# A change to a kernel

A Trainium2 kernel in Tile for eight cores. Each change is traced through the code before it is run; then its result is given, and at the end why.

## The inputs

From the reference program:

~~~python
D_MODEL = 1024
BATCH = 1
SEQ = 512
DEPTH = 2
A_HEADS = 4
A_KDIM = 128
A_VDIM = 128
A_CHUNK = 64
B_GROUPS = 4
B_GDIM = 128
B_CHUNK = 128
C_QHEADS = 8
C_KVHEADS = 2
C_HDIM = 64
C_WINDOW = 128
C_BLOCK = 128
ROPE_THETA = 500000.0
ROPE_DIM = C_HDIM // 4
N_BRANCH = 3
D_FF = 4 * D_MODEL
EPS = 1e-6
A_KW = A_HEADS * A_KDIM
A_VW = A_HEADS * A_VDIM
B_W = B_GROUPS * B_GDIM
C_QW = C_QHEADS * C_HDIM
C_KVW = C_KVHEADS * C_HDIM
BRANCH_W = A_VW
SPLIT_SIZES = (A_KW, A_VW, A_KW, A_KW, A_VW, B_W, B_W, C_QW, C_KVW, C_KVW, N_BRANCH * D_MODEL)
D_IN = sum(SPLIT_SIZES)
kernel_name = 'hybrid_hgrn2_gmlp_swa_encoder'
_drawn_inputs = setup_float32
def setup_float32(seed: int = 0) -> dict:
    key = jax.random.key(0)
    ks = jax.random.split(key, 14)
    f32 = jnp.float32
    def nrm(k, shape, scale):
        return jax.random.normal(k, shape, f32) * scale
    return {
        'x': nrm(ks[0], (BATCH, SEQ, D_MODEL), 1.0),
        'w_in': nrm(ks[1], (DEPTH, D_MODEL, D_IN), D_MODEL ** -0.5),
        'ln1': 1.0 + nrm(ks[2], (DEPTH, D_MODEL), 0.02),
        'lb_logits': nrm(ks[3], (DEPTH, 2, A_KW), 0.5),
        'a_norm': 1.0 + nrm(ks[4], (DEPTH, A_VDIM), 0.02),
        'w_s': nrm(ks[5], (DEPTH, B_GROUPS, B_CHUNK, B_CHUNK), B_CHUNK ** -0.5),
        'b_s': 1.0 + nrm(ks[6], (DEPTH, B_GROUPS, B_CHUNK), 0.1),
        'sink': nrm(ks[7], (DEPTH, C_QHEADS), 0.5),
        'w_br': nrm(ks[8], (DEPTH, N_BRANCH, BRANCH_W, D_MODEL), BRANCH_W ** -0.5),
        'w_out': nrm(ks[9], (DEPTH, D_MODEL, D_MODEL), D_MODEL ** -0.5),
        'ln2': 1.0 + nrm(ks[10], (DEPTH, D_MODEL), 0.02),
        'w_up': nrm(ks[11], (DEPTH, D_MODEL, D_FF), D_MODEL ** -0.5),
        'w_down': nrm(ks[12], (DEPTH, D_FF, D_MODEL), D_FF ** -0.5),
        'final_norm': 1.0 + nrm(ks[13], (D_MODEL,), 0.02),
    }
def setup_float32(seed=0):
    import zlib
    import numpy as np
    out = dict(_drawn_inputs(seed))
    spreads = {}
    factors = {}
    for name, (base, spread) in spreads.items():
        noise = np.random.default_rng([zlib.crc32(name.encode()), seed]).standard_normal(out[name].shape)
        drawn = base * np.exp(spread * noise) if base else spread * noise
        out[name] = jnp.asarray(drawn.astype(out[name].dtype))
    for name, factor in factors.items():
        out[name] = (out[name] * factor).astype(out[name].dtype)
    return out
def setup_inputs():
    return {k: jnp.asarray(v).astype(jnp.bfloat16) for k, v in setup_float32(0).items()}
~~~

## The kernel

This version passes the check below.

~~~python
import ml_dtypes
import numpy as np
from concourse import bass, mybir
A = mybir.AluOpType
F = mybir.ActivationFunctionType
X = mybir.AxisListType.X
BF = mybir.dt.bfloat16
F32 = mybir.dt.float32
U16 = mybir.dt.uint16
I32 = mybir.dt.int32
GROUPS = [list(range(8))]
EPS = 1e-6
ALL = ("core_a", "core_b", "hbm")
LNEXP = "natural_log_exp_and_others"
def input_shard_spec():
    return {
        "lb_logits": (None, None, ALL),
        "w_s": (None, ("core_a", "core_b"), None, None),
        "b_s": (None, ("core_a", "core_b"), None),
        "sink": (None, ALL),
        "w_up": (None, None, ALL),
        "w_down": (None, ALL, None),
    }
def _constants():
    i = np.arange(128)
    ident = np.eye(128)
    perm = np.zeros((128, 128))
    for base in (0, 64):
        for t in range(8):
            perm[base + t, base + 8 + t] = 1.0
            perm[base + 8 + t, base + t] = 1.0
    ones = np.ones((128, 128))
    r, c = i[:, None], i[None, :]
    neg = -1e30
    mask_prev = np.where(c < r, neg, 0.0)
    mask_next = np.where(c > r, neg, 0.0)
    same64, same32 = (r // 64) == (c // 64), (r // 32) == (c // 32)
    first_r, first_c = r % 32 < 16, (c // 32) % 2 == 0
    mid_f = 1.0 * (same32 & (r <= c)) - 1.0 * (same32 & first_r)
    mid_b = 1.0 * (same32 & (r >= c)) - 1.0 * (same32 & ~first_r)
    to_end_f, to_end_b = same64 & (r > c), same64 & (r < c)
    cum_f, cum_b = same64 & (r <= c), same64 & (r >= c)
    half_f = same32 & np.where(first_c, r > c, r <= c)
    half_b = same32 & np.where(first_c, r >= c, r < c)
    total = (r // 64) == np.array([0, 1, 1, 0])[None, :]
    packed = np.concatenate([ident, ones, perm, mask_prev, mask_next, mid_f, mid_b, to_end_f, to_end_b, cum_f, cum_b, half_f, half_b, total], axis=1)
    s, t = (i % 64)[:, None], (np.arange(256) % 64)[None, :]
    near = (s // 32) == (t // 32)
    diag = np.concatenate([near & (s <= t), near & (s >= t)], axis=1).astype(np.uint16)
    pos = np.arange(512, dtype=np.float64)
    inv = 500000.0 ** (-np.arange(8) * (2.0 / 16))
    ang = (pos[None, :].astype(np.float32) * inv[:, None].astype(np.float32)).astype(np.float64)
    cos = np.ones((128, 512))
    sin = np.zeros((128, 512))
    for base in (0, 64):
        cos[base : base + 8] = np.cos(ang)
        cos[base + 8 : base + 16] = np.cos(ang)
        sin[base : base + 8] = -np.sin(ang)
        sin[base + 8 : base + 16] = np.sin(ang)
    rope = np.concatenate([cos, sin], axis=1).astype(np.float32)
    return packed.astype(ml_dtypes.bfloat16), diag, rope
def kernel(tc, ins, outs):
    nc = tc.nc
    V, S, T, G = nc.vector, nc.scalar, nc.tensor, nc.gpsimd
    packed, diag, rope = _constants()
    c_packed = nc.inline_tensor(packed, name="c_packed")
    c_diag = nc.inline_tensor(diag, name="c_diag")
    c_rope = nc.inline_tensor(rope, name="c_rope")
    pid = nc.partition_id()
    par = (pid % 2) * 64
    with (
        tc.sbuf_pool(name="const", bufs=1) as cp,
        tc.sbuf_pool(name="weights", bufs=1) as wp,
        tc.sbuf_pool(name="work", bufs=1) as sp,
        tc.psum_pool(name="psum", bufs=1) as pp,
    ):
        def psum(name, main=False):
            return pp.tile([128, 512], F32, name=name, tag="main" if main else "side", bufs=5 if main else 3)
        def psum_bf(name, main=False):
            return pp.tile([128, 1024], BF, name=name, tag="main" if main else "side", bufs=5 if main else 3)
        def mm(out, lhsT, rhs, first, last, **kw):
            return T.matmul(out, lhsT=lhsT, rhs=rhs, start=first, stop=last, skip_group_check=True, **kw)
        def busy(n, src=None):
            p = psum("busy")
            for _ in range(n):
                mm(p[:], ident, xnow[0][:, 0, :] if src is None else src, True, True)
        xnow = [None]
        def bc(ap, n):
            return ap.unsqueeze(2).broadcast_to([ap.shape[0], ap.shape[1], n])
        SYNC = mybir.DependencyInfo(mybir.DependencyClass.Sync, mybir.DependencyReason.DATA)
        def after(inst, *earlier):
            for one in earlier:
                if one is not None:
                    tc.add_manual_dep(inst.ins, one.ins.name, SYNC, reason="pace")
            return inst
        def ld(out, in_, *earlier):
            return after(nc.sync.dma_start(out=out, in_=in_), *earlier)
        class Chain:
            def __init__(self, depth):
                self.depth, self.done, self.todo = depth, [], []
            def add(self, out, in_):
                self.todo.append((out, in_))
            def pump(self, n=None, anchor=None):
                n = len(self.todo) if n is None else n
                for _ in range(min(n, len(self.todo))):
                    prev = self.done[-self.depth] if len(self.done) >= self.depth else None
                    self.done.append(ld(*self.todo.pop(0), prev, anchor))
        x = ins["x"][0]
        NC = 13 * 128 + 4
        cst = cp.tile([128, NC], BF, name="cst")
        xo = sp.tile([64, 1024], BF, name="xo", tag="pr")
        ld(xo[:], x[bass.ds(pid * 64, 64), :])
        ld(cst[:, 0:256], c_packed[:, 0:256])
        ident, ones, perm = cst[:, 0:128], cst[:, 128:256], cst[:, 256:384]
        m_prev, m_next = cst[:, 384:512], cst[:, 512:640]
        MX, MY, MU, MW = [[cst[:, 640 + 256 * n + 128 * d : 768 + 256 * n + 128 * d] for d in range(2)] for n in range(4)]
        MT = [cst[:, 1664 + 2 * d : 1666 + 2 * d] for d in range(2)]
        rows0 = cp.tile([16, 128], BF, name="rows0")
        ld(rows0[:], ins["ln1"][:, :].rearrange("l (k p) -> (l k) p", p=128))
        NR = 30
        rows = cp.tile([NR, 128], BF, name="rows")
        ld(rows[0:16, :], ins["ln2"][:, :].rearrange("l (k p) -> (l k) p", p=128))
        ld(rows[16:24, :], ins["final_norm"][:].rearrange("(k p) -> k p", p=128))
        ld(rows[24:26, :], ins["lb_logits"][:, :, :].rearrange("j d k -> j (d k)"))
        ld(rows[26:28, :], ins["b_s"][:, :, :].rearrange("l g q -> (l g) q"))
        ld(rows[28:30, :], ins["a_norm"][:, :])
        sinks = cp.tile([128, 2], BF, name="sinks")
        w_in = [ins["w_in"][l].rearrange("(k p) n -> p k n", p=128) for l in range(2)]
        W = []
        for l in range(2):
            W.append(
                dict(
                    f=wp.tile([128, 8, 128], BF, name=f"wf{l}", tag="wf"),
                    q=wp.tile([128, 8, 128], BF, name=f"wq{l}", tag="wq"),
                    tm=wp.tile([128, 8, 320], BF, name=f"wtm{l}", tag="wtm"),
                    c=wp.tile([128, 8, 128], BF, name=f"wc{l}", tag="wc"),
                    gz=wp.tile([128, 8, 384], BF, name=f"wgz{l}", tag="wgz"),
                    g=wp.tile([128, 8, 512], BF, name=f"wg{l}", tag="wg"),
                    br=wp.tile([128, 12, 1024], BF, name=f"wbr{l}", tag="wbr"),
                    o=wp.tile([128, 8, 1024], BF, name=f"wo{l}", tag="wo"),
                    up=wp.tile([128, 8, 512], BF, name=f"wup{l}", tag="wup"),
                    dn=wp.tile([128, 4, 1024], BF, name=f"wdn{l}", tag="wdn"),
                    ws=wp.tile([128, 128], BF, name=f"wws{l}"),
                )
            )
        def in_parts(l):
            w, src = W[l], w_in[l]
            h, kv, p64 = (pid // 2) * 128, (pid // 4) * 64, pid * 64
            def part(dst, off, n):
                return dst, src[:, :, bass.ds(off, n)]
            return dict(
                f=[part(w["f"][:, :, 0:64], 1024 + p64, 64), part(w["f"][:, :, 64:128], 1536 + p64, 64)],
                c=[part(w["c"][:, :, 0:64], 3584 + p64, 64), part(w["c"][:, :, 64:128], 4096 + kv, 64)],
                tm=[
                    part(w["tm"][:, :, 0:128], 512 + h, 128),
                    part(w["tm"][:, :, 128:192], 3072 + p64, 64),
                    part(w["tm"][:, :, 192:256], 4224 + kv, 64),
                    part(w["tm"][:, :, 256:320], 2560 + p64, 64),
                ],
                q=[part(w["q"][:, :, 64 * d : 64 * d + 64], p64, 64) for d in range(2)],
                gz=[(w["gz"][:, :, 128 * b : 128 * b + 128], src[:, :, bass.ds(4352 + 1024 * b + pid * 128, 128)]) for b in (0, 2, 1)],
                g=[(w["g"][:, k : k + 2, :], src[:, k : k + 2, 2048:2560]) for k in range(0, 8, 2)],
            )
        def br_parts(l):
            src = ins["w_br"][l].rearrange("b (k p) n -> p (b k) n", p=128)
            return [(W[l]["br"][:, k, :], src[:, k, :]) for b in (2, 1, 0) for k in range(4 * b, 4 * b + 4)]
        def o_parts(l):
            src = ins["w_out"][l].rearrange("(k p) n -> p k n", p=128)
            return [(W[l]["o"][:, k, :], src[:, k, :]) for k in range(8)]
        def up_parts(l):
            src = ins["w_up"][l].rearrange("(k p) n -> p k n", p=128)
            return [(W[l]["up"][:, k : k + 2, :], src[:, k : k + 2, :]) for k in range(0, 8, 2)]
        def dn_parts(l):
            src = ins["w_down"][l].rearrange("(k p) n -> p k n", p=128)
            return [(W[l]["dn"][:, k, :], src[:, k, :]) for k in range(4)]
        S.preload_act_table_set(LNEXP)
        parts = in_parts(0)
        for one in parts["f"] + parts["tm"][0:2]:
            nc.scalar.dma_start(out=one[0], in_=one[1])
        for l in range(2):
            ld(sinks[:, l : l + 1], ins["sink"][l, :].unsqueeze(0).broadcast_to([128, 1]))
        rp = cp.tile([128, 1024], F32, name="rp")
        G.memset(rp[:, 0:512], 1.0)
        G.memset(rp[:, 512:1024], 0.0)
        for lo in (0, 64):
            ld(rp[lo : lo + 16, :], c_rope[lo : lo + 16, :])
        def zeros(name, shape):
            o = cp.tile(shape, BF, name=name)
            G.memset(o[:], 0.0)
            return o
        zz = zeros("zz", [128, 128])
        ycp = zeros("ycp", [128, 4, 128])
        ybp = zeros("ybp", [128, 4, 128])
        st = zeros("st", [128, 8, 128])
        qo, ko = zeros("qo", [128, 512]), zeros("ko", [128, 512])
        qz = [zeros("qzf", [128, 512]), zeros("qzb", [128, 512])]
        atd = [zeros("atf", [128, 256]), zeros("atb", [128, 256])]
        onef = cp.tile([128, 128], F32, name="onef")
        G.memset(onef[:], 1.0)
        E_ = mybir.EngineType
        fixed = tc.manual_schedule(engines={E_.PE, E_.Activation, E_.DVE, E_.Pool})
        fixed.__enter__()
        eps = cp.tile([128, 2], F32, name="eps")
        V.memset(eps[:, 0:1], EPS)
        V.memset(eps[:, 1:2], 40.0)
        forty = eps[:, 1:2]
        def rstd_exp(out, ss, scale, p=128):
            S.activation(out=out, in_=ss, func=F.Ln, scale=scale, bias=eps[0:p, 0:1])
            return S.activation(out=out, in_=out, func=F.Exp, scale=-0.5)
        xT = sp.tile([128, 8, 64], F32, name="xT0", tag="xT", bufs=2)
        tx = psum_bf("xot", True)
        for k in range(8):
            T.transpose(tx[:, 64 * k : 64 * k + 64], xo[:, 128 * k : 128 * k + 128], ident[0:64, 0:64])
        xin = tx[:, 0:512].rearrange("p (k f) -> p k f", k=8)
        vec = cp.tile([128, 46], F32, name="vec")
        t = psum_bf("rowt")
        T.transpose(t[:, 0:16], rows0[:], ident[0:16, 0:16])
        V.tensor_copy(vec[:, 0:16], t[:, 0:16])
        lnw = vec[:, 0:40].rearrange("p (w k) -> p w k", k=8)
        class Spread:
            def __init__(self, name, which, pieces):
                self.which, self.n, self.sent, self.added = which, 8 // pieces, 0, 0
                self.xn = sp.tile([128, 8, 512], BF, name="xn_" + name, tag="xn")
                self.rsx = sp.tile([128, 8, 65], F32, name="rsb_" + name, tag="rsb")
                self.rsb = self.rsx[:, :, 0:64]
                self.xw = sp.tile([128, 8, 64], BF, name="xw_" + name, tag="xw")
                self.sq = sp.tile([128, 8, 64], BF, name="sq_" + name, tag="sq")
                self.rs = sp.tile([128, 65], F32, name="rs_" + name, tag="rs")
                self.outs = [self.xn[:], self.rsx[:]]
            def cols(self, c):
                return slice(self.n * c, self.n * c + self.n)
            def piece(self, cc, sem, x_):
                sl = self.cols(self.sent)
                V.tensor_tensor(out=self.xw[:, sl], in0=x_[:, sl], in1=bc(lnw[:, self.which, sl], 64), op=A.mult)
                dst = self.xn[:, sl]
                n = cc.remote_dma_broadcast_einops(dst.rearrange("p k (r f) -> p k r f", r=8), self.xw[:, sl], remote_sem=sem, repeat="R p k f -> S p k R f")
                cc.wait_inc(sem, n, acquire=[dst])
                S.activation(out=self.sq[:, sl], in_=x_[:, sl], func=F.Square)
                self.sent += 1
            def add(self):
                if self.added == 0:
                    self.ss = psum("ss_spread")
                sl = self.cols(self.added)
                for k in range(sl.start, sl.stop):
                    mm(self.ss[:, 0:64], ones, self.sq[:, k, :], k == 0, k == 7)
                    for d in range(2):
                        mm(self.ss[64 * d : 64 * d + 64, 64:65], self.sq[:, k, :], ones[:, 0:1], False, k == 7)
                self.added += 1
            def scale(self, cc, sem):
                self.made = rstd_exp(self.rs[:], self.ss[:, 0:65], 1.0 / 1024)
                n = cc.remote_dma_broadcast_einops(self.rsx[:], self.rs[:], remote_sem=sem, repeat="R p f -> S p R f")
                cc.wait_inc(sem, n, acquire=[self.rsx[:]])
        sent = Spread("l0", 0, 2)
        with tc.collective(replica_groups=GROUPS, shared_outs=sent.outs, sems=3) as cc:
            for c in range(2):
                sent.piece(cc, cc.sems[c], xin)
                sent.add()
            sent.scale(cc, cc.sems[2])
        V.tensor_copy(xT[:], xin)
        t = psum_bf("rowt2")
        T.transpose(t[:, 0:NR], rows[:], ident[0:NR, 0:NR])
        V.tensor_copy(vec[:, 16:46], t[:, 0:NR])
        early = Chain(3)
        for one in parts["tm"][2:] + parts["q"]:
            early.add(*one)
        early.pump(anchor=sent.made)
        ld(cst[:, 256:NC], c_packed[:, 256:NC])
        for one in parts["c"]:
            early.add(*one)
        early.pump()
        m_diag = cp.tile([128, 512], U16, name="m_diag")
        ld(m_diag[:], c_diag[:, :])
        for one in parts["gz"]:
            early.add(*one)
        early.pump()
        for l in range(2):
            ld(W[l]["ws"][:], ins["w_s"][l, 0])
        early.depth = 3
        for one in parts["g"] + br_parts(0) + o_parts(0) + up_parts(0) + dn_parts(0):
            early.add(*one)
        early.pump()
        loads = early
        sm = cp.tile([128, 16], F32, name="sm")
        V.tensor_copy(sm[:, 0:2], sinks[:])
        V.tensor_scalar(out=sm[:, 2:4], in0=sm[:, 0:2], scalar1=-1.0, scalar2=None, op0=A.mult)
        lb, noml = sm[:, 4:5], sm[:, 6:7]
        V.tensor_tensor(out=lb, in0=vec[:, 40:41], in1=vec[:, 41:42], op=A.subtract)
        V.tensor_scalar(out=lb, in0=lb, scalar1=80.0, scalar2=None, op0=A.min)
        S.activation(out=lb, in_=lb, func=F.Exp)
        V.tensor_scalar(out=lb, in0=lb, scalar1=1.0, scalar2=None, op0=A.add)
        V.reciprocal(out=lb, in_=lb)
        V.tensor_scalar(out=noml, in0=lb, scalar1=1.0, scalar2=None, op0=A.subtract)
        def first_z(l, sent, c):
            w, xn = W[l], sent.xn
            if c == 0:
                sent.pz, sent.pq = psum("pz", True), psum("pq", True)
                mm(sent.pz[:], zz[0:1, :], ycp[0:1].rearrange("p i c -> p (i c)"), True, False)
            for i in range(4):
                for k in (2 * c, 2 * c + 1):
                    mm(sent.pz[:, 128 * i : 128 * i + 128], xn[:, k, 128 * i : 128 * i + 128], w["f"][:, k, :], False, k == 7)
        def first_q(l, sent, c):
            for k in (2 * c, 2 * c + 1):
                mm(sent.pq[:], W[l]["q"][:, k, :], sent.xn[:, k, :], k == 0, k == 7)
        def layer(l, sent, xT, lbB=None):
            nonlocal parts
            w = W[l]
            bs, sink, nsink, anorm = vec[:, 42 + l : 43 + l], sm[:, l : l + 1], sm[:, 2 + l : 3 + l], vec[:, 44 + l : 45 + l]
            xn, rsb, rs = sent.xn, sent.rsb, sent.rs[:, 0:64]
            xnow[0] = xn
            def f32t(name, tag=None):
                return sp.tile([128, 512], F32, name=name, tag=tag or name)
            def bft(name):
                return sp.tile([128, 512], BF, name=name)
            def quarters(ap):
                return ap.rearrange("p (i c) -> p i c", i=4)
            v8 = lambda ap: ap.rearrange("p (s f) -> p s f", s=8)
            def cols(wt, p, k0=0, k1=8):
                for k in range(k0, k1):
                    mm(p[:], wt[:, k, :], xn[:, k, :], k == 0, k == 7)
            yA = sp.tile([128, 8, 64], BF, name="yA")
            yB = sp.tile([128, 8, 64], BF, name="yB")
            yC = sp.tile([128, 8, 64], BF, name="yC")
            tg = sp.tile([128, 3, 8, 64], BF, name="tg")
            stat = sp.tile([128, 8], F32, name="stat")
            stats = sp.tile([128, 8, 8], F32, name="stats")
            rC = sp.tile([128, 8, 64], BF, name="rC")
            rG = sp.tile([128, 3, 8, 64], BF, name="rG")
            rB = sp.tile([128, 8, 64], BF, name="rB")
            rA = sp.tile([128, 8, 64], BF, name="rA")
            for c in range(2 * l, 4):
                first_z(l, sent, c)
            for c in range(2, 4 * l):
                first_q(l, sent, c)
            pz, pq = sent.pz, sent.pq
            rsT = sp.tile([128, 4], F32, name="rsT")
            for j in range(2):
                V.tensor_copy(rsT[64 * j : 64 * j + 64, :], sent.rsx[64 * j : 64 * j + 64, j::2, 64])
            qb = bft("qb")
            def q_out():
                S.activation(out=qb[:], in_=pq[:], func=F.Copy, scale=noml if l else -1.0)
            block = tc.collective(replica_groups=GROUPS, shared_outs=[stats[:], rC[:], rG[:], rB[:], rA[:]], sems=7)
            cc = block.__enter__()
            def a2a(dst, src, k):
                n = cc.remote_dma_broadcast_einops(dst, src, remote_sem=cc.sems[k], rearrange="R p S f -> S p R f")
                cc.wait_inc(cc.sems[k], n, acquire=[dst])
            tms = sp.tile([128, 4, 320], BF, name="tms")
            ptm = {}
            def token_major(i, lo=0, hi=320):
                p = ptm[i] = psum("ptm", bool(l) and i == 3)
                for k in range(8):
                    mm(p[:, lo:hi], xn[:, k, 128 * i : 128 * i + 128], w["tm"][:, k, lo:hi], k == 0, k == 7)
            def token_out(i, lo=0, hi=320):
                if (l and i >= 2) or (lo and i < 2):
                    V.tensor_scalar(out=tms[:, i, lo:hi], in0=ptm[i][:, lo:hi], scalar1=rsT[:, i : i + 1], scalar2=None, op0=A.mult)
                    return
                S.activation(out=tms[:, i, lo:hi], in_=ptm[i][:, lo:hi], func=F.Copy, scale=rsT[:, i : i + 1])
            cut_ = 192 if l == 0 else 320
            vA = tms[:, :, 0:128]
            token_major(0, 0, cut_)
            token_major(1, 0, cut_)
            token_major(2, 0, cut_)
            zc = bft("zc")
            cosr, sinr = f32t("cosr"), f32t("sinr")
            G.tensor_tensor(out=v8(cosr[:]), in0=rp[:, 0:512].rearrange("p (s f) -> p s f", s=8), in1=rsb, op=A.mult)
            G.tensor_tensor(out=v8(sinr[:]), in0=rp[:, 512:1024].rearrange("p (s f) -> p s f", s=8), in1=rsb, op=A.mult)
            e, L1 = f32t("e"), f32t("L1")
            L1b = sp.tile([128, 4, 128], BF, name="L1b")
            for i in range(4):
                sl = slice(128 * i, 128 * i + 128)
                V.tensor_scalar(out=e[:, sl], in0=pz[:, sl], scalar1=rsT[:, i : i + 1], scalar2=-40.0, op0=A.mult, op1=A.max)
            for h in range(2):
                sl = slice(256 * h, 256 * h + 256)
                S.activation(out=e[:, sl], in_=e[:, sl], func=F.Exp, scale=-1.0)
                l1b = L1b[:, 2 * h : 2 * h + 2, :]
                l1 = L1[:, sl].rearrange("p (i c) -> p i c", i=2)
                if l == 0:
                    S.activation(out=L1[:, sl], in_=e[:, sl], func=F.Ln, bias=1.0)
                    V.tensor_copy(l1b, l1)
                else:
                    le = sp.tile([128, 2, 128], F32, name="le", bufs=2)
                    V.tensor_tensor(out=le[:], in0=e[:, sl].rearrange("p (i c) -> p i c", i=2), in1=lbB[:].unsqueeze(1).broadcast_to([128, 2, 128]), op=A.mult)
                    S.activation(out=L1[:, sl], in_=e[:, sl], func=F.Ln, bias=1.0)
                    S.activation(out=le[:], in_=le[:], func=F.Ln, bias=1.0)
                    V.tensor_tensor(out=l1b, in0=l1, in1=le[:], op=A.subtract)
            rr = f32t("rr")
            S.activation(out=rr[:], in_=L1[:], func=F.Exp, scale=-1.0)
            token_out(0, 0, cut_)
            if l:
                q_out()
            kkT = bft("kkT")
            V.tensor_scalar(out=kkT[:], in0=rr[:], scalar1=1.0, scalar2=None, op0=A.subtract)
            def sums(M, name):
                p = psum(name, True)
                for i in range(4):
                    for d in range(2):
                        mm(p[64 * d : 64 * d + 64, 128 * i : 128 * i + 128], L1b[:, i, 64 * d : 64 * d + 64], M[d], True, True)
                return p
            pX = sums(MX, "pX")
            pY = psum("pY", True)
            for d in range(2):
                mm(quarters(pY[:])[:, :, 64 * d : 64 * d + 64], MY[d], L1b[:, :, 64 * d : 64 * d + 64], True, True)
            pD = psum("pD")
            for i in range(4):
                for d in range(2):
                    n = 6 - 2 * i if d else 2 * i
                    mm(pD[64 * d : 64 * d + 64, n : n + 2], L1b[:, i, 64 * d : 64 * d + 64], MT[d], True, True)
            xx = f32t("xx")
            V.tensor_scalar(out=xx[:], in0=pX[:], scalar1=80.0, scalar2=-80.0, op0=A.min, op1=A.max)
            if not l:
                token_out(1, 0, cut_)
            E2T = bft("E2T")
            S.activation(out=E2T[:], in_=pY[:], func=F.Exp, scale=-1.0)
            if l:
                token_out(1)
            if l:
                token_major(3)
            pk = psum_bf("pk", True)
            for i in range(4):
                T.transpose(pk[:, 128 * i : 128 * i + 128], kkT[:, 128 * i : 128 * i + 128], ident)
            if not l:
                token_major(3, 0, cut_)
                token_out(2, 0, cut_)
            ksT = bft("ksT")
            V.tensor_tensor(out=ksT[:], in0=kkT[:], in1=E2T[:], op=A.mult)
            if l:
                token_out(2)
                token_out(3)
            Ek, Ed, Wx, E1 = bft("Ek"), bft("Ed"), bft("Wx"), bft("E1")
            pW = sums(MW, "pW")
            S.activation(out=Ek[:], in_=xx[:], func=F.Exp)
            if not l:
                token_out(3, 0, cut_)
            dec = sp.tile([128, 8], F32, name="dec")
            S.activation(out=dec[:], in_=pD[:, 0:8], func=F.Exp, scale=-1.0)
            pS = [psum("pS0", True), psum("pS1", True)]
            def step(n):
                return pS[n % 2][:, 128 * (n // 2) : 128 * (n // 2) + 128]
            for n in range(7):
                for d in range(2):
                    i, j = divmod(7 - n if d else n, 2)
                    tk = slice(64 * j, 64 * j + 64)
                    mm(step(n)[64 * d : 64 * d + 64, :], ksT[tk, 128 * i + 64 * d : 128 * i + 64 * d + 64], vA[tk, i, :], True, True)
            S.activation(out=Wx[:], in_=pW[:], func=F.Exp, scale=-1.0)
            S.copy(st[:, 1, :], step(0))
            if l == 0:
                cols(w["q"], pq)
                q_out()
            S.activation(out=Ed[:], in_=xx[:], func=F.Exp, scale=-1.0)
            pU = sums(MU, "pU")
            S.activation(out=E1[:], in_=pU[:], func=F.Exp, scale=-1.0)
            pc = psum("pc")
            cols(w["c"], pc)
            t1, t2 = bft("t1"), bft("t2")
            av, au = tms[:, :, 128:192], tms[:, :, 256:320]
            gt = sp.tile([128, 4, 64], F32, name="gt")
            G.tensor_tensor(out=gt[:], in0=av, in1=av, op=A.mult)
            C1 = 0.044715 * 1.5957691216057308
            us = sp.tile([128, 2, 256], F32, name="us", tag="rr")
            gut = us[:, 0].rearrange("p (i c) -> p i c", i=4)
            gub = sp.tile([128, 2, 4, 64], F32, name="gub")
            gv, gu = gub[:, 0], gub[:, 1]
            kd, qd = bft("kd"), bft("qd")
            def chain(n):
                V.scalar_tensor_tensor(out=st[:, n + 1, :], in0=st[:, n, :], scalar=dec[:, n : n + 1], in1=step(n), op0=A.mult, op1=A.add)
            def half(ap, d, h):
                return ap[64 * d : 64 * d + 64, 0:512].rearrange("p (b h t) -> p b h t", h=2, t=32)[:, :, h, :]
            V.tensor_tensor(out=kd[:], in0=pk[:, 0:512], in1=Ek[:], op=A.mult)
            for d in range(2):
                V.tensor_tensor(out=half(ko, d, d), in0=half(pk, d, d), in1=half(Wx, d, d), op=A.mult)
            steps = iter(range(1, 7))
            def chain_on(now):
                if now:
                    chain(next(steps))
            for n in range(1 if l else 6):
                chain_on(True)
            for d in range(2):
                V.tensor_tensor(out=half(qo, d, 1 - d), in0=half(qb, d, 1 - d), in1=half(Wx, d, 1 - d), op=A.mult)
                chain_on(l)
            V.tensor_tensor(out=qd[:], in0=qb[:], in1=Ed[:], op=A.mult)
            chain_on(l)
            V.scalar_tensor_tensor(out=gt[:], in0=gt[:], scalar=1.0 / 0.044715, in1=av, op0=A.add, op1=A.mult)
            S.activation(out=gt[:], in_=gt[:], func=F.Exp, scale=-C1)
            chain_on(l)
            V.tensor_tensor(out=qz[0][0:64, :], in0=qb[0:64, :], in1=E1[0:64, :], op=A.mult)
            G.tensor_tensor(out=qz[1][64:128, :], in0=qb[64:128, :], in1=E1[64:128, :], op=A.mult)
            chain_on(l)
            assert next(steps, None) is None
            pO = psum("pO", True)
            for b in range(8):
                i, j = b // 2, b % 2
                mm(pO[64 * j : 64 * j + 64, 64 * i : 64 * i + 64], ko[:, 64 * b : 64 * b + 64], qo[:, 64 * b : 64 * b + 64], True, True)
            pd = [psum("pdf", True), psum("pdb", True)]
            for b in range(8):
                i, j = b // 2, b % 2
                for d in range(2):
                    ft = slice(64 * d, 64 * d + 64)
                    mm(pd[d][64 * j : 64 * j + 64, 64 * i : 64 * i + 64], kd[ft, 64 * b : 64 * b + 64], qd[ft, 64 * b : 64 * b + 64], True, True)
            poA = [psum("poA0", True), psum("poA1", True)]
            for p in poA:
                mm(p[:, 0:256], zz[0:1, :], ycp[0:1].rearrange("p i c -> p (i c)")[:, 0:256], True, False)
            S.copy(out=zc[:], in_=pc[:])
            ato = sp.tile([128, 256], BF, name="ato")
            S.copy(out=ato[:], in_=pO[:, 0:256])
            pgz, gx = {}, {}
            def gate_mm(b, k0, k1):
                if k0 == 0:
                    pgz[b] = psum("pgz")
                cols(w["gz"][:, :, 128 * b : 128 * b + 128], pgz[b], k0, k1)
            psw = psum("psw")
            mm(psw[:], perm, zc[:], True, True)
            G.tensor_tensor(out=t1[:], in0=zc[:], in1=cosr[:], op=A.mult)
            def o_part(b, lhsT, rhs, last):
                mm(poA[b % 2][:, 64 * (b // 2) : 64 * (b // 2) + 64], lhsT, rhs, False, last)
            for n in range(1, 8):
                for d in range(2):
                    b = 7 - n if d else n
                    o_part(b, st[:, n, :], qz[d][:, 64 * b : 64 * b + 64], False)
            sqv = sp.tile([128, 4, 64], F32, name="sqv")
            qh = sp.tile([64, 512], BF, name="qh")
            kh = sp.tile([64, 512], BF, name="kh")
            V.tensor_scalar(out=gt[:], in0=gt[:], scalar1=1e18, scalar2=None, op0=A.min)
            S.activation(out=gt[:], in_=gt[:], func=F.Ln, bias=1.0)
            S.activation(out=gt[:], in_=gt[:], func=F.Exp, scale=-1.0)
            G.tensor_tensor(out=gv, in0=gt[:], in1=av, op=A.mult)
            for d in range(2):
                V.copy_predicated(atd[d][:], m_diag[:, 256 * d : 256 * d + 256], pd[d][:, 0:256])
            V.tensor_tensor(out=t2[:], in0=psw[:], in1=sinr[:], op=A.mult)
            V.tensor_tensor(out=qh[:], in0=t1[0:64, :], in1=t2[0:64, :], op=A.add)
            V.tensor_tensor(out=kh[:], in0=t1[64:128, :], in1=t2[64:128, :], op=A.add)
            for b in range(8):
                i, j = b // 2, b % 2
                tk = slice(64 * j, 64 * j + 64)
                for at in (ato, atd[0], atd[1]):
                    o_part(b, vA[tk, i, :], at[tk, 64 * i : 64 * i + 64], at is atd[1])
            gate_mm(0, 0, 3)
            for j in range(2):
                V.tensor_tensor(
                    out=yA[:].rearrange("p (i j) f -> p i j f", j=2)[:, :, j, :],
                    in0=quarters(poA[j][:, 0:256]),
                    in1=rsb.rearrange("p (i j) f -> p i j f", j=2)[:, :, j, :],
                    op=A.mult,
                )
            a2a(rA[:], yA[:], 4)
            mx = sp.tile([128, 24], F32, name="mx")
            pr = sp.tile([128, 4, 384], BF, name="pr", tag="pr")
            pT = sp.tile([128, 4, 384], BF, name="pT")
            V.tensor_scalar(out=mx[:, 16:20], in0=rsT[:], scalar1=0.125, scalar2=None, op0=A.mult)
            V.tensor_scalar(out=mx[:, 20:24], in0=rsT[:], scalar1=-0.125, scalar2=None, op0=A.mult)
            spans = [(max(0, n - 1), min(3, n + 1) + 1) for n in range(4)]
            psc = {}
            for n, (lo, hi) in enumerate(spans):
                p = psc[n] = psum("psc", True)
                nk = (hi - lo) * 128
                mm(p[:, 0:nk], qh[:, 128 * n : 128 * n + 128], kh[:, 128 * lo : 128 * hi], True, False)
                if n > 0:
                    mm(p[:, 0:128], ident, m_prev, False, n == 3)
                if n < 3:
                    mm(p[:, nk - 128 : nk], ident, m_next, False, True)
            def own_gate():
                pg = psum("pg", True)
                for h in range(4):
                    for k in range(8):
                        mm(pg[:, 64 * h : 64 * h + 64], w["g"][:, k, 128 * h : 128 * h + 128], sent.xw[:, k, :], k == 0, k == 7)
                return pg
            def gate_in(b):
                gx[b] = sp.tile([128, 512], F32, name="gtmp", bufs=2)
                V.tensor_tensor(out=v8(gx[b][:]), in0=v8(pgz[b][:]), in1=rsb, op=A.mult)
            def gate_out(b):
                S.activation(out=tg[:, b], in_=v8(gx[b][:]), func=F.Tanh, scale=0.5)
            def gate_send(*which):
                for b in which:
                    a2a(rG[:, b], tg[:, b], (2, 5, 6)[b])
            def soft(n0):
                two = slice(n0, n0 + 2)
                for n in (n0, n0 + 1):
                    V.reduce_max(out=mx[:, n : n + 1], in_=psc[n][:, 0 : (spans[n][1] - spans[n][0]) * 128], axis=X)
                V.tensor_tensor(out=mx[:, 4 + n0 : 6 + n0], in0=mx[:, two], in1=mx[:, 20 + n0 : 22 + n0], op=A.mult)
                V.tensor_scalar(out=mx[:, 4 + n0 : 6 + n0], in0=mx[:, 4 + n0 : 6 + n0], scalar1=nsink, scalar2=None, op0=A.min)
                for n in (n0, n0 + 1):
                    nk = (spans[n][1] - spans[n][0]) * 128
                    S.activation(out=pr[:, n, 0:nk], in_=psc[n][:, 0:nk], func=F.Exp, scale=mx[:, 16 + n : 17 + n], bias=mx[:, 4 + n : 5 + n], accum_out=mx[:, 8 + n : 9 + n])
            def turn_p(n, eng):
                lo, hi = spans[n]
                nk = (hi - lo) * 128
                t = psum_bf("ptr", True)
                for b in range(hi - lo):
                    T.transpose(t[:, 128 * b : 128 * b + 128], pr[:, n, 128 * b : 128 * b + 128], ident)
                (S.copy if eng is S else V.tensor_copy)(out=pT[:, n, 0:nk], in_=t[:, 0:nk])
            def filler(i, k0, k1):
                if l:
                    gate_mm(0, k0, k1)
                else:
                    token_major(i, cut_, 320)
            def filler_out(i):
                if l == 0:
                    token_out(i, cut_, 320)
            wsT = sp.tile([128, 128], BF, name="wsT")
            tw = psum_bf("wst")
            T.transpose(tw[:, 0:128], W[l]["ws"][:], ident)
            S.activation(out=sqv[:], in_=gv, func=F.Square)
            S.copy(out=wsT[:], in_=tw[:, 0:128])
            soft(0)
            oa = sp.tile([128, 4, 64], F32, name="oa")
            oaf = oa[:].rearrange("p h f -> p (h f)")
            va = rA[:].rearrange("p (h two) f -> p h two f", two=2)
            sqa = sp.tile([128, 4, 64], BF, name="sqa")
            soft(2)
            filler(0, 3, 5)
            filler_out(0)
            filler(1, 5, 6)
            filler_out(1)
            V.tensor_reduce(out=stat[:, 0:4], in_=gv, axis=X, op=A.add)
            V.tensor_reduce(out=stat[:, 4:8], in_=sqv[:], axis=X, op=A.add)
            n = cc.remote_dma_broadcast_einops(stats[:], stat[:], remote_sem=cc.sems[0], repeat="R p f -> S p R f")
            cc.wait_inc(cc.sems[0], n, acquire=[stats[:]])
            G.tensor_tensor(out=oa[:], in0=va[:, :, 0, :], in1=va[:, :, 1, :], op=A.add)
            turn_p(0, V)
            turn_p(1, V)
            S.activation(out=mx[:, 12:16], in_=mx[:, 4:8], func=F.Exp, bias=sink)
            filler(2, 6, 7)
            filler_out(2)
            turn_p(2, S)
            filler(3, 7, 8)
            turn_p(3, S)
            filler_out(3)
            if l:
                gate_in(0)
            else:
                gate_mm(0, 3, 6)
            pg = own_gate()
            V.tensor_tensor(out=mx[:, 8:12], in0=mx[:, 8:12], in1=mx[:, 12:16], op=A.add)
            V.reciprocal(out=mx[:, 8:12], in_=mx[:, 8:12])
            S.activation(out=gut, in_=au, func=F.Square)
            pq_ = psum("pvo", True)
            for n, (lo, hi) in enumerate(spans):
                for b in range(lo, hi):
                    mm(pq_[:, 64 * n : 64 * n + 64], pT[:, n, 128 * (b - lo) : 128 * (b - lo) + 128], tms[:, b, 192:256], b == lo, b == hi - 1)
            zg = sp.tile([128, 256], F32, name="zg")
            V.tensor_tensor(out=quarters(zg[:]), in0=quarters(pg[:, 0:256]), in1=rs.unsqueeze(1).broadcast_to([128, 4, 64]), op=A.mult)
            V.scalar_tensor_tensor(out=gut, in0=gut, scalar=1.0 / 0.044715, in1=au, op0=A.add, op1=A.mult)
            V.tensor_tensor(out=ycp[:, :, bass.ds(par, 64)], in0=quarters(pq_[:, 0:256]), in1=bc(mx[:, 8:12], 64), op=A.mult)
            S.activation(out=us[:, 1], in_=zg[:], func=F.Exp, scale=-1.0)
            S.activation(out=us[:, 0], in_=us[:, 0], func=F.Exp, scale=-C1)
            V.tensor_scalar(out=us[:], in0=us[:], scalar1=1e18, scalar2=None, op0=A.min)
            ms = sp.tile([128, 16], F32, name="ms")
            mean, var, sq_, y = ms[:, 0:4], ms[:, 4:8], ms[:, 8:12], ms[:, 12:16]
            V.tensor_reduce(out=ms[:, 0:8], in_=stats[:].rearrange("p r c -> p c r"), axis=X, op=A.add)
            V.tensor_scalar(out=ms[:, 0:8], in0=ms[:, 0:8], scalar1=1.0 / 512, scalar2=None, op0=A.mult)
            V.tensor_tensor(out=sq_, in0=mean, in1=mean, op=A.mult)
            V.tensor_tensor(out=var, in0=var, in1=sq_, op=A.subtract)
            V.tensor_scalar(out=var, in0=var, scalar1=0.0, scalar2=None, op0=A.max)
            S.activation(out=sqa[:], in_=oa[:], func=F.Square)
            ga, gb, gc = (2, 1, None) if l else (0, 2, 1)
            gate_mm(ga, 0 if l else 6, 4 if l else 8)
            t = psum_bf("yct", True)
            for i in range(4):
                T.transpose(t[:, 128 * i : 128 * i + 128], ycp[:, i, :], ident)
            psa = psum("psa", True)
            mm(psa[:, 0:256], ones, sqa[:], True, True)
            V.tensor_copy(yC[:], v8(t[:, 0:512]))
            S.activation(out=us[:], in_=us[:], func=F.Ln, bias=1.0)
            S.activation(out=y, in_=var, func=F.Ln, bias=eps[:, 0:1])
            S.activation(out=y, in_=y, func=F.Exp, scale=-0.5)
            S.activation(out=us[:], in_=us[:], func=F.Exp, scale=-1.0)
            rsa = sp.tile([128, 256], F32, name="rsa")
            S.activation(out=rsa[:], in_=psa[:, 0:256], func=F.Ln, scale=1.0 / 128, bias=eps[:, 0:1])
            S.activation(out=rsa[:], in_=rsa[:], func=F.Exp, scale=-0.5)
            a2a(rC[:], yC[:], 1)
            G.tensor_tensor(out=gu, in0=gut, in1=au, op=A.mult)
            G.tensor_tensor(out=zg[:], in0=zg[:], in1=us[:, 1], op=A.mult)
            vn = sp.tile([128, 4, 64], BF, name="vn")
            for i in range(4):
                V.tensor_scalar(out=vn[:, i, :], in0=gv[:, i, :], scalar1=mean[:, i : i + 1], scalar2=y[:, i : i + 1], op0=A.subtract, op1=A.mult)
            if l:
                gate_mm(ga, 4, 8)
            else:
                gate_in(0)
                gate_out(0)
                ga, gb, gc = 2, 1, None
                gate_mm(ga, 0, 8)
            if l:
                gate_out(0)
            pm = psum("pm", True)
            mm(pm[:, 0:256], wsT[:], vn[:], True, True)
            gate_mm(gb, 0, 3)
            V.scalar_tensor_tensor(out=ybp[:, :, bass.ds(par, 64)], in0=pm[:, 0:256].rearrange("p (i c) -> p i c", i=4), scalar=bs, in1=gu, op0=A.add, op1=A.mult)
            t = psum_bf("ybt", True)
            for i in range(4):
                T.transpose(t[:, 128 * i : 128 * i + 128], ybp[:, i, :], ident)
            gate_mm(gb, 3, 8)
            gate_in(ga)
            gate_out(ga)
            V.tensor_copy(yB[:], v8(t[:, 0:512]))
            a2a(rB[:], yB[:], 3)
            gate_send(0, 2)
            V.tensor_tensor(out=oaf, in0=oaf, in1=zg[:], op=A.mult)
            ya = sp.tile([128, 4, 64], BF, name="ya")
            V.scalar_tensor_tensor(out=ya[:].rearrange("p h f -> p (h f)"), in0=oaf, scalar=anorm, in1=rsa[:], op0=A.mult, op1=A.mult)
            gate_in(gb)
            gate_out(gb)
            if gc:
                gate_mm(gc, 0, 8)
                gate_in(gc)
                gate_out(gc)
            gate_send(1)
            block.__exit__(None, None, None)
            def pair_sum(src, name):
                o = sp.tile([128, 4, 64], BF, name=name)
                v = src[:].rearrange("p (h two) f -> p h two f", two=2)
                V.tensor_tensor(out=o[:], in0=v[:, :, 0, :], in1=v[:, :, 1, :], op=A.add)
                return o
            yc = pair_sum(rC, "yc")
            yb = pair_sum(rB, "yb")
            mg = {}
            pbr = {}
            for b, yv in ((0, ya), (2, yc), (1, yb)):
                p = pbr[b] = psum(f"pbr{b}", True)
                for j in range(8):
                    for k in range(4):
                        mm(p[:, 64 * j : 64 * j + 64], w["br"][:, 4 * b + k, 128 * j : 128 * j + 128], yv[:, k, :], k == 0, k == 3)
            if l == 0:
                dlb = cp.tile([128, 128], F32, name="dlb")
                V.tensor_scalar(out=dlb[:], in0=ident, scalar1=lb, scalar2=None, op0=A.mult)
                plb = psum("plb")
                mm(plb[:, 0:128], onef[:], dlb[:], True, True)
                lbB = cp.tile([128, 128], F32, name="lbB")
                S.copy(out=lbB[:], in_=plb[:, 0:128])
            busy(4)
            mT = sp.tile([128, 8, 64], BF, name="mT")
            for b in (0, 2, 1):
                if b == 1:
                    V.tensor_tensor(out=mT[:], in0=mg[0][:], in1=mg[2][:], op=A.add)
                m = sp.tile([128, 8, 64], BF, name=f"mg{b}")
                V.scalar_tensor_tensor(out=m[:], in0=rG[:, b], scalar=1.0, in1=v8(pbr[b][:]), op0=A.add, op1=A.mult)
                mg[b] = m
            V.tensor_tensor(out=mT[:], in0=mT[:], in1=mg[1][:], op=A.add)
            x2 = sp.tile([128, 8, 64], F32, name="x2", tag="L1")
            xh = sp.tile([128, 8, 64], BF, name="xh")
            xa = sp.tile([128, 8, 512], BF, name="xa")
            with tc.collective(replica_groups=GROUPS, shared_outs=[xa[:]], sems=4) as cc:
                for c in range(4):
                    sl = slice(2 * c, 2 * c + 2)
                    po = psum("pout")
                    for j in range(2 * c, 2 * c + 2):
                        for k in range(8):
                            mm(po[:, 64 * (j % 2) : 64 * (j % 2) + 64], w["o"][:, k, 128 * j : 128 * j + 128], mT[:, k, :], k == 0, k == 7)
                    V.scalar_tensor_tensor(out=x2[:, sl], in0=po[:, 0:128].rearrange("p (j f) -> p j f", j=2), scalar=0.5, in1=xT[:, sl], op0=A.mult, op1=A.add)
                    V.tensor_tensor(out=xh[:, sl], in0=x2[:, sl], in1=bc(lnw[:, 2 + l, sl], 64), op=A.mult)
                    n = cc.remote_dma_broadcast_einops(
                        xa[:, sl].rearrange("p k (r f) -> p k r f", r=8), xh[:, sl], remote_sem=cc.sems[c], repeat="R p k f -> S p k R f"
                    )
                    cc.wait_inc(cc.sems[c], n, acquire=[xa[:, sl]])
            pu = [psum(f"pu{n}", True) for n in range(4)]
            sq2 = sp.tile([128, 8, 64], BF, name="sq2", tag="sq")
            S.activation(out=sq2[:], in_=x2[:], func=F.Square)
            r2 = sp.tile([128, 64], F32, name="r2")
            for c in range(4):
                for n in range(4):
                    for k in (2 * c, 2 * c + 1):
                        up_ = mm(pu[n][:], w["up"][:, k, 128 * n : 128 * n + 128], xa[:, k, :], k == 0, k == 7)
                if c == 1:
                    made = up_
                if c == 2:
                    pss = psum("pss")
                    for k in range(8):
                        mm(pss[:, 0:64], ones, sq2[:, k, :], k == 0, k == 7)
                    V.tensor_scalar(out=r2[:], in0=pss[:, 0:64], scalar1=1.0 / 1024, scalar2=EPS, op0=A.mult, op1=A.add)
                    V.reciprocal(out=r2[:], in_=r2[:])
            hh = sp.tile([128, 4, 512], BF, name="hh", tag="pr")
            for n in range(4):
                rl = sp.tile([128, 512], BF, name="rl", tag="le", bufs=2)
                S.activation(out=rl[:], in_=pu[n][:], func=F.Relu)
                V.tensor_tensor(out=hh[:, n, :], in0=rl[:], in1=rl[:], op=A.mult)
            if l == 0:
                parts = in_parts(1)
                for key in ("f", "q", "tm", "c"):
                    for one in parts[key]:
                        loads.add(*one)
                loads.pump(anchor=made)
            x3 = sp.tile([128, 8, 64], F32, name="x3", tag="xT", bufs=2)
            rda = sp.tile([128, 4, 8, 128], BF, name="rda")
            S.preload_act_table_set(LNEXP)
            nxt = Spread("l1", 1, 4) if l == 0 else None
            if nxt:
                nxt.lbB = lbB
            block = tc.collective(replica_groups=GROUPS, shared_outs=[rda[:]] + (nxt.outs if nxt else []), sems=9 if nxt else 4)
            cc = block.__enter__()
            def finish(c):
                psr = psum("psr", True)
                for r in range(8):
                    mm(psr[:, 0:128], ident, rda[:, c, r, :], r == 0, r == 7)
                sl = slice(2 * c, 2 * c + 2)
                V.tensor_tensor(out=x3[:, sl], in0=psr[:, 0:128].rearrange("p (j f) -> p j f", j=2), in1=r2[:].unsqueeze(1).broadcast_to([128, 2, 64]), op=A.mult)
                V.tensor_tensor(out=x3[:, sl], in0=x3[:, sl], in1=x2[:, sl], op=A.add)
            def down(c):
                dsend = sp.tile([128, 8, 2, 64], BF, name=f"ds{c}", tag="gtmp", bufs=2)
                p = [psum("pdn"), psum("pdn")]
                order = [(jj, k) for k in range(4) for jj in range(2)] if c == 0 else [(jj, k) for jj in range(2) for k in range(4)]
                for jj, k in order:
                    j = 2 * c + jj
                    mm(p[jj][:], w["dn"][:, k, 128 * j : 128 * j + 128], hh[:, k, :], k == 0, k == 3)
                for jj in range(2):
                    (S.copy if jj else V.tensor_copy)(out=dsend[:, :, jj, :], in_=p[jj][:].rearrange("p (s f) -> p s f", s=8))
                n = cc.remote_dma_broadcast_einops(rda[:, c], dsend[:].rearrange("p s j f -> p s (j f)"), remote_sem=cc.sems[c], rearrange="R p S f -> S p R f")
                cc.wait_inc(cc.sems[c], n, acquire=[rda[:, c]])
            for c in range(3):
                down(c)
            if nxt:
                finish(0)
                nxt.piece(cc, cc.sems[4], x3)
                down(3)
                finish(1)
                nxt.piece(cc, cc.sems[5], x3)
                finish(2)
                nxt.piece(cc, cc.sems[6], x3)
                first_z(1, nxt, 0)
                nxt.add()
                finish(3)
                nxt.piece(cc, cc.sems[7], x3)
                nxt.add()
                first_q(1, nxt, 0)
                nxt.add()
                nxt.add()
                first_z(1, nxt, 1)
                first_q(1, nxt, 1)
                nxt.scale(cc, cc.sems[8])
                block.__exit__(None, None, None)
                for one_ in parts["g"] + parts["gz"] + br_parts(1) + o_parts(1) + up_parts(1) + dn_parts(1):
                    loads.add(*one_)
                loads.pump(anchor=nxt.made)
                return nxt, x3
            ft = [psum_bf("fint0"), psum_bf("fint1")]
            pss = psum("fss")
            xw = sp.tile([128, 8, 64], BF, name="xw_fin", tag="xw")
            sq = sp.tile([128, 8, 64], BF, name="sq_fin", tag="sq")
            def turn(c):
                for k in (2 * c, 2 * c + 1):
                    mm(pss[0:64, 0:1], sq[:, k, :], ones[:, 0:1], k == 0, k == 7)
                    T.transpose(ft[c % 2][0:64, 128 * k : 128 * k + 128], xw[:, k, :], ident)
            for c in range(4):
                if c == 1:
                    down(3)
                    block.__exit__(None, None, None)
                finish(c)
                if c:
                    turn(c - 1)
                sl = slice(2 * c, 2 * c + 2)
                V.tensor_tensor(out=xw[:, sl], in0=x3[:, sl], in1=bc(lnw[:, 4, sl], 64), op=A.mult)
                S.activation(out=sq[:, sl], in_=x3[:, sl], func=F.Square)
            turn(3)
            rf = sp.tile([64, 1], F32, name="rf")
            rstd_exp(rf[:], pss[0:64, 0:1], 1.0 / 1024, 64)
            fo = sp.tile([64, 4, 256], BF, name="fo", tag="e")
            fa = wp.tile([64, 4, 8, 256], BF, name="fa", tag="wbr")
            with tc.collective(replica_groups=GROUPS, shared_outs=[fa[:]], sems=4) as cc:
                for c in range(4):
                    piece = ft[c % 2][0:64, 256 * c : 256 * c + 256]
                    if c % 2:
                        S.activation(out=fo[:, c, :], in_=piece, func=F.Copy, scale=rf[:])
                    else:
                        V.tensor_scalar(out=fo[:, c, :], in0=piece, scalar1=rf[:], scalar2=None, op0=A.mult)
                    n = cc.remote_dma_broadcast_einops(fa[:, c], fo[:, c, :], remote_sem=cc.sems[c], repeat="R p f -> S p R f")
                    cc.wait_inc(cc.sems[c], n, acquire=[fa[:, c]])
            for c in range(4):
                ld(outs[0][0][:, 256 * c : 256 * c + 256].rearrange("(r p) f -> p r f", r=8), fa[:, c])
        sent, x3 = layer(0, sent, xT)
        layer(1, sent, x3, sent.lbB)
        fixed.__exit__(None, None, None)
~~~

## The check

Each version is built for the chip and then run in the instruction-level simulator with its race detector on. The run must end, and the outputs must be finite and agree with the reference within bounds. A version can fail by a data race, a semaphore race, a deadlock, NaN or inf, wrong values, a read of memory that it has not written, or a refusal by the build. The simulator fills memory that was never written with NaN and refuses most reads of bytes that still belong to an earlier tile. Tile gives a tile its slot at its first write; tiles of one tag take their slots in the order in which the code first writes them, while other ready work may be reordered; a deadlock over slots is found when the kernel is built. The race detector takes semaphore waits and drains, with what follows from them, as order. Queue order serves between TensorE's matmuls and transposes, except in the row-tile case below; on another engine it does not order a compute instruction's write after an earlier compute instruction's read, whatever the distance. It also counts as data races, when nothing orders them, two engines on one PSUM bank and 32-partition quadrant, reads included; two matmuls from different row tiles of one tiling mode into one bank and quadrant; and two Pool instructions in which different Q7 cores both read or both write the same 16 partitions, the cores being counted from each operand's start partition. A wait on an engine's compute instruction covers its earlier compute instructions. Most reads of SBUF or PSUM bytes last written under another tensor's name are refused, padding included.

## Change 1, to the kernel above

~~~diff
--- before.py
+++ after.py
@@ -1,6 +1,7 @@
 import ml_dtypes
 import numpy as np
 from concourse import bass, mybir
+from concourse.replica_groups import PhysicalAddress, get_dma_mask_from_physical, logical_to_physical_core_id
 A = mybir.AluOpType
 F = mybir.ActivationFunctionType
 X = mybir.AxisListType.X
@@ -851,18 +852,33 @@
             rf = sp.tile([64, 1], F32, name="rf")
             rstd_exp(rf[:], pss[0:64, 0:1], 1.0 / 1024, 64)
             fo = sp.tile([64, 4, 256], BF, name="fo", tag="e")
-            fa = wp.tile([64, 4, 8, 256], BF, name="fa", tag="wbr")
-            with tc.collective(replica_groups=GROUPS, shared_outs=[fa[:]], sems=4) as cc:
+            fa = wp.tile([64, 2, 8, 512], BF, name="fa", tag="wbr")
+            with tc.collective(replica_groups=GROUPS, shared_outs=[fa[:]], sems=2) as cc:
                 for c in range(4):
                     piece = ft[c % 2][0:64, 256 * c : 256 * c + 256]
                     if c % 2:
                         S.activation(out=fo[:, c, :], in_=piece, func=F.Copy, scale=rf[:])
                     else:
                         V.tensor_scalar(out=fo[:, c, :], in0=piece, scalar1=rf[:], scalar2=None, op0=A.mult)
-                    n = cc.remote_dma_broadcast_einops(fa[:, c], fo[:, c, :], remote_sem=cc.sems[c], repeat="R p f -> S p R f")
-                    cc.wait_inc(cc.sems[c], n, acquire=[fa[:, c]])
-            for c in range(4):
-                ld(outs[0][0][:, 256 * c : 256 * c + 256].rearrange("(r p) f -> p r f", r=8), fa[:, c])
+                for arm in tc.SwitchCoreId([E_.Pool, E_.SP]):
+                    me = arm.logical % 8
+                    chip = [logical_to_physical_core_id(arm.logical - me + r, arm.node_id_4) for r in range(8)]
+                    masks = [get_dma_mask_from_physical(one, chip[0]) for one in chip]
+                    to = PhysicalAddress.from_phys(chip[0], node_id=arm.node_id_4)
+                    for h in range(2):
+                        cc.remote_dma(
+                            fa[:, h, me, :],
+                            fo[:, 2 * h : 2 * h + 2, :].rearrange("p c f -> p (c f)"),
+                            remote_sem=cc.sems[h],
+                            pid=to.pnc,
+                            routing_id=to.rid,
+                            dma_engine_mask=masks[me],
+                        )
+                    if me == 0:
+                        for h in range(2):
+                            cc.wait_inc(cc.sems[h], sum(m.bit_count() for m in masks), acquire=[fa[:, h]])
+                        for h in range(2):
+                            ld(outs[0][0][:, 512 * h : 512 * h + 512].rearrange("(r p) f -> p r f", r=8), fa[:, h])
         sent, x3 = layer(0, sent, xT)
         layer(1, sent, x3, sent.lbB)
         fixed.__exit__(None, None, None)
~~~

### Trace

1. The diff, hunk by hunk.
 - The import adds `PhysicalAddress`, `get_dma_mask_from_physical` and `logical_to_physical_core_id`.
 - `fa` goes from [64, 4, 8, 256] to [64, 2, 8, 512], BF, tag `wbr`, and `sems` goes from 4 to 2.
 - The four broadcasts and four waits inside `for c in range(4)` go. The writes of `fo` from `ft[c % 2]` stay.
 - A `tc.SwitchCoreId([E_.Pool, E_.SP])` is added. Each arm issues two `cc.remote_dma` calls to the group's first core.
 - In the arm with `me == 0` stand two `cc.wait_inc` and two `ld` to `outs`. The four output loads that every core ran go.

2. Space. Old `fa` is 4*8*256*2 = 16384 bytes per partition; new `fa` is 2*8*512*2 = 16384. The tag `wbr` is sized by [128, 12, 1024] BF, 24576 bytes. Nothing grows.

3. Source slices. `fo` is [64, 4, 256].
 - h=0: `fo[:, 0:2, :].rearrange("p c f -> p (c f)")` is [64, 512], pieces 0 and 1, model columns 0 to 511.
 - h=1: pieces 2 and 3, columns 512 to 1023.
 - The two inner dims are adjacent (256 steps of one, then step 256), so the merge is a contiguous run of 1024 bytes. The partition stays dim 0, as the Trainium skill's rule on partitions asks.

4. Are the pieces themselves right? Piece c reads `ft[c % 2][0:64, 256c : 256c+256]`. `turn(c)` transposes k = 2c and 2c+1 into `ft[c % 2]` at 128k, which is 256c and 256c+128. c=0: tile 0, 0 to 255. c=3: tile 1, 768 to 1023. These lines are unchanged, and every piece lands in its own slice of `fo`.

5. Destination slices. `fa[:, h, me, :]` is [64, 512] at element offset (8h + me)*512.
 - Sender 0, h=0: 0 to 511. Sender 3, h=1: (8+3)*512 = 5632 to 6143. Sender 7, h=1: 7680 to 8191, the tile's last element.
 - The 16 regions are disjoint and fill the 8192 elements. No two senders meet in one byte, so write against write between cores closes by arithmetic.

6. Output. `ld(outs[0][0][:, 512h : 512h+512].rearrange("(r p) f -> p r f", r=8), fa[:, h])` has p=64, r=8, f=512 on both sides. Row 64r + p takes `fa[p, h, r, :]`. Core r loaded `x[bass.ds(pid * 64, 64), :]`, so its rows are 64r to 64r+63. Does `me` agree with `pid`? `me = arm.logical % 8` and pid runs over the logical cores, the group being `list(range(8))`. With one group the two are equal, and values land in the right rows.

7. Addressing. `chip[r]` is the physical id of logical core `arm.logical - me + r`, so `chip[0]` is the group's first core in every arm. `to` is made from it, and `pid=to.pnc`, `routing_id=to.rid` name it. In arm 0 the target is the core itself, a send to self. The old broadcast's `"R p f -> S p R f"` included each core's own slot as well, so the first core's own slot must be filled too, and here the arm sends it. Whether the helper takes equal source and destination is in an unseen line.

8. Semaphore arithmetic. Core r sends with `dma_engine_mask=masks[me]`, the mask from `chip[me]` to `chip[0]`. Core 0 computes all eight masks with the same function and waits for `sum(m.bit_count() for m in masks)`. Sender and receiver use identical masks, so the sum equals all increments if each engine in the mask posts one. The Trainium skill's DMA page says each participating engine's last descriptor posts +1, and that only the full count means all data landed. Here the wait is for the full sum, and each half has its own semaphore: `cc.sems[0]` for h=0, `cc.sems[1]` for h=1. Can an h=1 completion fill the h=0 count? No, they are separate. How `remote_dma` scales an increment is not printed.

9. Cores with `me != 0`. Nobody increments their `cc.sems[h]`, since all sends go to `chip[0]`, and they do not wait. No wait hangs there and no increment is left without a waiter. On core 0 both semaphores are waited to their sum, so reuse after the collective is ordered.

10. Is the target ready? `fa` takes the slot of `wbr1`, whose last readers are the layer 1 `pbr` matmuls. `shared_outs=[fa[:]]` still names the whole tile, so the readiness exchange covers core 0's slot before a peer writes.

11. Are the `fo` reads ordered? Each send reads slices written by VectorE (even c) and ScalarE (odd c) before the switch. Dependencies are tracked by access, and the switch is scheduled as a unit, so Pool waits on both engines. `fo` has tag `e`, and its slot has no later tenant. A send that completes late reads bytes that nobody overwrites.

12. Engines in the arms. Sends and waits go with Pool, and `ld` is `nc.sync.dma_start` on SP; `[E_.Pool, E_.SP]` lists both. ScalarE, VectorE and TensorE have nothing inside. The load reads `fa[:, h]` after `cc.wait_inc(..., acquire=[fa[:, h]])`, which stands before it in the same arm. Is a load before a wait possible on SP? The acquire names precisely the bytes of the load, so the data dependency holds it. Both waits precede both loads, which costs only overlap.

13. Never-written bytes. On core 0 all of `fa[:, h]` is covered by eight senders. On the other cores `fa` is never read. Their `outs` stay unwritten, where before every core wrote all 512 rows. Does the check read the outputs of all cores? No printed line says. If outputs are per core and all are compared, NaN would be found there; the design counts on the first core's copy. This is the largest open point.

14. Build rules. The collective holds direct `remote_dma` calls in place of the helper, within a switch inside a manual schedule that covers Pool but not SP. The transfer has 64 partitions, plain bf16 to bf16, no cast. The skill's warning about remote writes beside crossbar transposes finds no DMA transpose here; the transposes are TensorE's.

15. Weighing. Shapes, regions, counts, readiness and ordering close. What stays open is builder behaviour for the switch, and whether seven cores may leave `outs` unwritten. The riskiest new access is core 0's load of `fa[:, h]`, closed by `cc.wait_inc(cc.sems[h], sum(m.bit_count() for m in masks), acquire=[fa[:, h]])`. The forecast is a pass, with NaN or a build refusal as the lesser possibilities.

Verdict before the run: it passes the check (chance of passing: 72 in 100).

### Result

The version passed the check.

## Why change 1 passed

A near version read memory that it had not written, or went out of bounds:

~~~text
concourse.bass_interp.WorkerFailure: Worker process crashed during simulation: 2 (exit code 1), 3 (exit code 1), 4 (exit code 1), 5 (exit code 1), 6 (exit code 1), 8 (exit code 1)
Worker 2 raised RuntimeError: Attempt to read data for sbuf tensor fa_2295 (id: 220) accessed memory that's potentially conflicting with
- wbr1_143 (line 140, id: 28)
(The other workers' errors are in this exception's `raised`, and on stderr.)
~~~

From that version to this one:

~~~diff
--- before.py
+++ after.py
@@ -861,5 +861,5 @@
                     else:
                         V.tensor_scalar(out=fo[:, c, :], in0=piece, scalar1=rf[:], scalar2=None, op0=A.mult)
-                for arm in tc.SwitchCoreId([E_.Pool]):
+                for arm in tc.SwitchCoreId([E_.Pool, E_.SP]):
                     me = arm.logical % 8
                     chip = [logical_to_physical_core_id(arm.logical - me + r, arm.node_id_4) for r in range(8)]
@@ -878,6 +878,6 @@
                         for h in range(2):
                             cc.wait_inc(cc.sems[h], sum(m.bit_count() for m in masks), acquire=[fa[:, h]])
-            for h in range(2):
-                ld(outs[0][0][:, 512 * h : 512 * h + 512].rearrange("(r p) f -> p r f", r=8), fa[:, h])
+                        for h in range(2):
+                            ld(outs[0][0][:, 512 * h : 512 * h + 512].rearrange("(r p) f -> p r f", r=8), fa[:, h])
         sent, x3 = layer(0, sent, xT)
         layer(1, sent, x3, sent.lbB)
~~~

The place most easily broken is who reads `fa`. Every send goes to `chip[0]`, so only the first core's `fa` is filled; on the other seven those bytes were last written under the name of the `wbr` tile of layer 1.

The near version kept `ld(outs[0][0][:, 512 * h : 512 * h + 512]..., fa[:, h])` after the collective, on every core. Its message shows that: worker 2 was refused a read of `fa_2295` because the bytes conflict with `wbr1_143`. Worker 1 is absent from the list of crashed workers, as is 7; worker 1 is likely the first core, and why 7 is missing is not shown.

Here both loads stand under `if me == 0:`, and `E_.SP` joins the switch so that the SP queue takes part in the arms. On the first core, `cc.wait_inc(cc.sems[h], sum(m.bit_count() for m in masks), acquire=[fa[:, h]])` announces the count. The call holds no engine itself; the load of `fa[:, h]` in the same arm waits for that arm's count. The masks are computed alike on sender and receiver, and the eight senders' slices `fa[:, h, me, :]` cover each half. The rule is in the check's text and the message; the cover comes from the code.

The trace in hindsight. The forecast was right. Steps 5, 8, 12 and 13 decided it: full cover on the first core, matching counts, the load tied to `acquire`, and "On the other cores `fa` is never read".

Step 12 is false in "Sends and waits go with Pool": `wait_inc` by default executes nothing on any engine; inside the first core's arm the load alone waits, so "costs only overlap" has no basis either.

Step 9 is right that nothing hangs on the other cores, but false in "Nobody increments their `cc.sems[h]`" and "they do not wait": no peer sends there, yet the join pads their count up to the one announced in arm 0, and that padded count is waited for by the end of the kernel.

Step 10's readiness exchange and step 8's increment per engine rested on lines not printed; step 13's doubt about unwritten `outs` and step 14's about the switch are settled by the pass, for this check only.

To carry over. When an all-to-all-cores send becomes a gather onto one core, check that every read of the gathered buffer runs only on that core, as in its arm here, unless the other cores have written those bytes under the buffer's own name, since elsewhere the buffer still holds an earlier tile's bytes or was never written, and check that the announced count there sums all senders' increments.
